# Retention heads: the eight sample streams' output matmuls are spread over the last tile's GEMM slot and state updates, and the key scaling for the first streams is issued earlier

A Trainium2 kernel in raw Bass, reviewed for correctness before it was run.

## The reference

~~~python
import jax, jax.numpy as jnp
from jax import lax
import numpy as np
D_MODEL = 1024
BATCH = 1
SEQ = 1024
DEPTH = 1
DEC_BATCH = 8
DEC_SEQ = 16
PAST_LEN = 512
CHUNK = 64
RET_HEADS = 4
RET_DK = D_MODEL // RET_HEADS
RET_DV = D_MODEL // RET_HEADS
HG_DK = 128
HG_HEADS = D_MODEL // HG_DK
HG_DV = D_MODEL // HG_HEADS
HG_BLOCK = 16
D_FF = 4 * D_MODEL
ROPE_BASE = 10000.0
EPS = 1e-6
RET_QK = RET_HEADS * RET_DK
RET_V = RET_HEADS * RET_DV
HG_QK = HG_HEADS * HG_DK
HG_V = HG_HEADS * HG_DV
IN_SIZES = (RET_QK, RET_QK, RET_V, RET_V, HG_QK, HG_QK, HG_V, HG_V, D_MODEL, D_MODEL)
D_IN = RET_QK * 2 + RET_V * 2 + HG_QK * 2 + HG_V * 2 + D_MODEL * 2
kernel_name = 'retnet_hgrn2_gated_parallel_stream'
def _rms_norm(x, g):
    xf = x.astype(jnp.float32)
    y = xf * lax.rsqrt(jnp.mean(xf * xf, axis=-1, keepdims=True) + EPS)
    return (y * g.astype(jnp.float32)).astype(x.dtype)
def _head_rms(x):
    return x * lax.rsqrt(jnp.mean(x * x, axis=-1, keepdims=True) + EPS)
def _split_cols(z):
    offs = np.cumsum(IN_SIZES)[:-1].tolist()
    return jnp.split(z, offs, axis=-1)
def _ret_log_gamma():
    g = 1.0 - np.exp(np.linspace(np.log(1.0 / 32), np.log(1.0 / 512), RET_HEADS))
    return jnp.asarray(np.log(g), dtype=jnp.float32)
def _rope(x, pos):
    d = x.shape[-1]
    inv = ROPE_BASE ** (-jnp.arange(0, d, 2, dtype=jnp.float32) / d)
    ang = pos.astype(jnp.float32)[:, None] * inv[None, :]
    cos = jnp.cos(ang)[None, :, None, :]
    sin = jnp.sin(ang)[None, :, None, :]
    x1, x2 = x[..., : d // 2], x[..., d // 2:]
    return jnp.concatenate([x1 * cos - x2 * sin, x1 * sin + x2 * cos], axis=-1)
def _retention(q, k, v, s0, chunk):
    B, T, H, dk = q.shape
    dv = v.shape[-1]
    n = T // chunk
    lg = _ret_log_gamma()
    idx = jnp.arange(chunk, dtype=jnp.float32)
    dmat = jnp.exp(jnp.abs(idx[:, None] - idx[None, :])[None] * lg[:, None, None])
    xi = jnp.exp((idx + 1.0)[:, None] * lg[None, :])
    zeta = jnp.exp((chunk - 1.0 - idx)[:, None] * lg[None, :])
    dec_c = jnp.exp(chunk * lg)
    qc = q.reshape(B, n, chunk, H, dk)
    kc = k.reshape(B, n, chunk, H, dk)
    vc = v.reshape(B, n, chunk, H, dv)
    scores = jnp.einsum('bnqhd,bnkhd->bnhqk', qc, kc) * dmat[None, None]
    intra = jnp.einsum('bnhqk,bnkhe->bnqhe', scores, vc)
    qx = jnp.moveaxis(qc * xi[None, None, :, :, None], 1, 0)
    kz = jnp.moveaxis(kc * zeta[None, None, :, :, None], 1, 0)
    vs = jnp.moveaxis(vc, 1, 0)
    def step(s, inp):
        q_i, k_i, v_i = inp
        cross = jnp.einsum('bchd,bhde->bche', q_i, s)
        s_new = dec_c[None, :, None, None] * s + jnp.einsum('bchd,bche->bhde', k_i, v_i)
        return s_new, cross
    s_last, cross = lax.scan(step, s0, (qx, kz, vs))
    out = intra + jnp.moveaxis(cross, 0, 1)
    return out.reshape(B, T, H, dv), s_last
def _hgrn2(q, k, v, logf, s0, block):
    B, T, H, dk = q.shape
    dv = v.shape[-1]
    n = T // block
    to_blocks = lambda a: jnp.moveaxis(a.reshape(B, n, block, H, a.shape[-1]), 1, 0)
    tri = jnp.tril(jnp.ones((block, block), dtype=bool))
    def step(s, inp):
        q_i, k_i, v_i, lf_i = inp
        b = jnp.cumsum(lf_i, axis=1)
        inter = jnp.einsum('bthd,bhde->bthe', q_i * jnp.exp(b), s)
        diff = b[:, :, None] - b[:, None, :]
        diff = jnp.where(tri[None, :, :, None, None], diff, -jnp.inf)
        att = jnp.einsum('bthd,btshd->bhts', q_i, jnp.exp(diff) * k_i[:, None])
        intra = jnp.einsum('bhts,bshe->bthe', att, v_i)
        b_last = b[:, -1]
        k_dec = k_i * jnp.exp(b_last[:, None] - b)
        s_new = jnp.exp(b_last)[..., None] * s + jnp.einsum('bshd,bshe->bhde', k_dec, v_i)
        return s_new, inter + intra
    s_last, out = lax.scan(step, s0, (to_blocks(q), to_blocks(k), to_blocks(v), to_blocks(logf)))
    return jnp.moveaxis(out, 0, 1).reshape(B, T, H, dv), s_last
def _layer(x, pos, s_ret, s_hg, lb, w_in, w_a, w_b, w_out, w_up, w_down,
           g_pre_mix, g_post_mix, g_pre_ffn, g_post_ffn, ret_chunk, hg_block):
    B, T, _ = x.shape
    f32 = jnp.float32
    h = _rms_norm(x, g_pre_mix)
    z = h @ w_in
    q_a, k_a, v_a, g_a, q_b, f_b, i_b, g_b, m_a, m_b = _split_cols(z)
    qa = _rope(q_a.astype(f32).reshape(B, T, RET_HEADS, RET_DK), pos)
    ka = _rope(k_a.astype(f32).reshape(B, T, RET_HEADS, RET_DK), pos) * (RET_DK ** -0.5)
    va = v_a.astype(f32).reshape(B, T, RET_HEADS, RET_DV)
    o_a, s_ret_new = _retention(qa, ka, va, s_ret, ret_chunk)
    o_a = _head_rms(o_a).reshape(B, T, RET_V)
    y_a = (jax.nn.silu(g_a.astype(f32)) * o_a).astype(x.dtype) @ w_a
    lbh = lb.reshape(HG_HEADS, HG_DK)
    f = lbh + (1.0 - lbh) * jax.nn.sigmoid(f_b.astype(f32).reshape(B, T, HG_HEADS, HG_DK))
    qb = q_b.astype(f32).reshape(B, T, HG_HEADS, HG_DK)
    vb = i_b.astype(f32).reshape(B, T, HG_HEADS, HG_DV)
    o_b, s_hg_new = _hgrn2(qb, 1.0 - f, vb, jnp.log(f), s_hg, hg_block)
    o_b = _head_rms(o_b).reshape(B, T, HG_V)
    y_b = (jax.nn.silu(g_b.astype(f32)) * o_b).astype(x.dtype) @ w_b
    mix = jax.nn.sigmoid(m_a) * y_a + jax.nn.sigmoid(m_b) * y_b
    x = x + _rms_norm(mix @ w_out, g_post_mix)
    u = jnp.square(jax.nn.relu(_rms_norm(x, g_pre_ffn) @ w_up))
    x = x + _rms_norm(u @ w_down, g_post_ffn)
    return x, s_ret_new, s_hg_new
def setup_inputs(seed: int = 0) -> dict:
    key = jax.random.key(seed)
    ks = jax.random.split(key, 16)
    f32 = jnp.float32
    nrm = lambda k, shape, s: jax.random.normal(k, shape, f32) * s
    return {
        'x_prompt': nrm(ks[0], (BATCH, SEQ, D_MODEL), 1.0),
        'x_sample': nrm(ks[1], (DEC_BATCH, DEC_SEQ, D_MODEL), 1.0),
        'state_ret': nrm(ks[2], (DEPTH, DEC_BATCH, RET_HEADS, RET_DK, RET_DV), 0.5),
        'state_hgrn': nrm(ks[3], (DEPTH, DEC_BATCH, HG_HEADS, HG_DK, HG_DV), 0.5),
        'lb_logits': nrm(ks[4], (DEPTH + 1, HG_QK), 0.5),
        'w_in': nrm(ks[5], (DEPTH, D_MODEL, D_IN), D_MODEL ** -0.5),
        'w_a': nrm(ks[6], (DEPTH, RET_V, D_MODEL), RET_V ** -0.5),
        'w_b': nrm(ks[7], (DEPTH, HG_V, D_MODEL), HG_V ** -0.5),
        'w_out': nrm(ks[8], (DEPTH, D_MODEL, D_MODEL), D_MODEL ** -0.5),
        'w_up': nrm(ks[9], (DEPTH, D_MODEL, D_FF), D_MODEL ** -0.5),
        'w_down': nrm(ks[10], (DEPTH, D_FF, D_MODEL), D_FF ** -0.5),
        'g_pre_mix': 1.0 + nrm(ks[11], (DEPTH, D_MODEL), 0.05),
        'g_post_mix': 1.0 + nrm(ks[12], (DEPTH, D_MODEL), 0.05),
        'g_pre_ffn': 1.0 + nrm(ks[13], (DEPTH, D_MODEL), 0.05),
        'g_post_ffn': 1.0 + nrm(ks[14], (DEPTH, D_MODEL), 0.05),
    }
def reference(x_prompt, x_sample, state_ret, state_hgrn, lb_logits, w_in, w_a, w_b, w_out,
              w_up, w_down, g_pre_mix, g_post_mix, g_pre_ffn, g_post_ffn):
    f32 = jnp.float32
    lb_all = jnp.cumsum(jax.nn.softmax(lb_logits.astype(f32), axis=0), axis=0)
    B, T, _ = x_prompt.shape
    Bs, Ts, _ = x_sample.shape
    pos_p = jnp.arange(T, dtype=jnp.int32)
    pos_s = PAST_LEN + jnp.arange(Ts, dtype=jnp.int32)
    xp, xs = x_prompt, x_sample
    ret_p, hg_p, ret_s, hg_s = [], [], [], []
    for l in range(DEPTH):
        weights = (lb_all[l], w_in[l], w_a[l], w_b[l], w_out[l], w_up[l], w_down[l],
                   g_pre_mix[l], g_post_mix[l], g_pre_ffn[l], g_post_ffn[l])
        zr = jnp.zeros((B, RET_HEADS, RET_DK, RET_DV), f32)
        zh = jnp.zeros((B, HG_HEADS, HG_DK, HG_DV), f32)
        xp, sr, sh = _layer(xp, pos_p, zr, zh, *weights, CHUNK, HG_BLOCK)
        ret_p.append(sr)
        hg_p.append(sh)
        xs, sr2, sh2 = _layer(xs, pos_s, state_ret[l].astype(f32), state_hgrn[l].astype(f32),
                              *weights, Ts, Ts)
        ret_s.append(sr2)
        hg_s.append(sh2)
    return (xp, xs,
            jnp.stack(ret_p).astype(x_prompt.dtype), jnp.stack(hg_p).astype(x_prompt.dtype),
            jnp.stack(ret_s).astype(state_ret.dtype), jnp.stack(hg_s).astype(state_hgrn.dtype))
_drawn_inputs = setup_inputs
def setup_inputs(seed=0):
    import zlib
    import numpy as np
    out = dict(_drawn_inputs(seed))
    spreads = {}
    factors = {}
    for name, (base, spread) in spreads.items():
        noise = np.random.default_rng([zlib.crc32(name.encode()), seed]).standard_normal(out[name].shape)
        drawn = base * np.exp(spread * noise) if base else spread * noise
        out[name] = __import__('jax').numpy.asarray(drawn.astype(out[name].dtype))
    for name, factor in factors.items():
        out[name] = (out[name] * factor).astype(out[name].dtype)
    return out
~~~

## The kernel before

This version passed the check below.

Parts that the change does not touch are left out, as marked.

~~~python
import concourse.bass as bass
from concourse import mybir
from contextlib import ExitStack
F32 = mybir.dt.float32
F32R = mybir.dt.float32r
U32 = mybir.dt.uint32
ALU = mybir.AluOpType
ACT = mybir.ActivationFunctionType
P = 128
D = 1024
KT = D // P
TP = 1024
NS, TS = 8, 16
T = TP + NS * TS
NT = T // P
NTP = TP // P
CH = T // 3
NC = 3
TPC = NT // NC
RH, RD = 4, 256
HH, HD = 8, 128
FF = 4 * D
DIN = 10 * D
LEV = 7
LEVS = 4
PAST = 512
EPS = 1e-6
RET_SLOTS = 8 * NC
HG_BLOCKS = 5
HG_SLOTS = HG_BLOCKS * NC
RA = 8
HA = 3
R_NORM = (12, 15, 18)
H_NORM = (8, 11, 13)
# ... lines 35 to 44 left out
def program(nc, a, o, scr):
    ctx = ExitStack()
    with ctx:
        def sem(name):
            return ctx.enter_context(nc.semaphore(name))
        def sb(name, shape, dt=F32, stack=ctx):
            return stack.enter_context(nc.sbuf_tensor(name, shape, dt))
# ... lines 52 to 54 left out
        OF = [sb(f"OF{i}", [P, D], F32, pf) for i in range(2)]
        pf.close()
        XH, XL = sb("XH", [P, KT, T], F32R), sb("XL", [P, KT, T], F32R)
        WRAW = [sb(f"WRAW{i}", [P, 1024]) for i in range(2)]
        WHI = [sb(f"WHI{i}", [P, KT, P], F32R) for i in range(2)]
        WLO = [sb(f"WLO{i}", [P, KT, P], F32R) for i in range(2)]
# ... lines 61 to 63 left out
        LB = sb("LB", [P, 2, HH])
        LBM = sb("LBM", [P, HH])
        LBC = sb("LBC", [P, 2, HH])
# ... lines 67 to 71 left out
        psum = [ctx.enter_context(nc.psum_tensor(f"bank{i}", [P, 512], F32)) for i in range(8)]
        PT, PSC, PRB, PO, PST = psum[3], psum[4], psum[5], psum[6], psum[7]
        p0 = ExitStack()
        XR = [sb(f"XR{i}", [P, D], F32, p0) for i in range(NT)]
        HR = [sb(f"HR{i}", [P, D], F32, p0) for i in range(2)]
        TM = [sb(f"TM{i}", [P, 4, P], F32, p0) for i in range(2)]
        SQJ = sb("SQJ", [P, D], F32, p0)
        p0.close()
        pa = ExitStack()
        ZST = [sb(f"ZST{i}", [P, T], F32, pa) for i in range(2)]
        KVT = [sb(f"KVT{i}", [P, 2, 256], F32, pa) for i in range(2)]
        ATT = [sb(f"ATT{i}", [P, P], F32, pa) for i in range(2)]
        SQ = sb("SQ", [P, 2, CH], F32, pa)
        SG = sb("SG", [P, 2, CH], F32, pa)
        MS = sb("MS", [P, TPC], F32, pa)
        RST = sb("RST", [P, TPC], F32, pa)
        DG = sb("DG", [P, TPC, P], F32, pa)
        UB = sb("UB", [P, 2, CH], F32, pa)
        ones = sb("ones", [P, P], F32, pa)
        MK = sb("MK", [P, LEV, 64], U32, pa)
        RM = sb("RM", [P, NS], F32, pa)
        pr = ExitStack()
        ZQ = sb("ZQ", [P, 2, T], F32, pr)
        ZK = sb("ZK", [P, 2, T], F32, pr)
        ZV = sb("ZV", [P, 2, T], F32, pr)
        ZG = [sb(f"ZG{i}", [P, 2, CH], F32, pr) for i in range(2)]
        QR = sb("QR", [P, 2, T], F32, pr)
        KR = sb("KR", [P, 2, T], F32, pr)
        QX = ZQ
        RTMP = sb("RTMP", [P, 2, CH], F32, pr)
        PTMP = sb("PTMP", [P, 2, CH], F32, pr)
        CS = sb("CS", [P, 2, T], F32, pr)
        HC = sb("HC", [P, 4 * P + 12], F32, pr)
        XI = HC[:, 0:2 * P].rearrange("p (a n) -> p a n", a=2)
        DM = HC[:, 2 * P:4 * P].rearrange("p (a n) -> p a n", a=2)
        ZETA, G128, G16 = (HC[:, 4 * P + i:4 * P + i + 1] for i in range(3))
        SR = sb("SR", [P, 2, RD], F32, pr)
# ... lines 109 to 113 left out
        HZ = [sb(f"HZ{i}", [P, T], F32, ph) for i in range(4)]
        FG = HZ[1]
        KK, PP, RR = (sb(n, [P, T], F32, ph) for n in ("KK", "PP", "RR"))
        QP, KRH = (sb(n, [P, T], F32, ph) for n in ("QP", "KRH"))
        OH = QP
        QE = [sb(f"QE{i}", [P, LEV, CH // 2], F32, ph) for i in range(2)]
        KE = [sb(f"KE{i}", [P, LEV, CH], F32, ph) for i in range(2)]
        FT = sb("FT", [P, CH], F32, ph)
        SH = sb("SH", [P, HD], F32, ph)
        SH8 = sb("SH8", [P, NS, HD], F32, ph)
        KM8 = [(SQ, SG, UB)[b // 3][:, 1, (b % 3) * HD:(b % 3 + 1) * HD] for b in range(NS)]
        URAW = sb("URAW", [P, CH], F32, ph)
        UA = [[HZ[k // NC][:, k % NC * CH:(k % NC + 1) * CH] for k in range(KT - 1)] + [URAW[:, :]]] + \
# ... lines 127 to 130 left out
        MIX = sb("MIX", [P, KT, T], F32, pb)
# ... lines 132 to 135 left out
        MG = [sb(f"MG{i}", [P, T], F32, pb) for i in range(2)]
# ... lines 137 to 139 left out
        WOH, WOL = sb("WOH", [P, KT, D], F32R, pd), sb("WOL", [P, KT, D], F32R, pd)
# ... lines 141 to 147 left out
        GB = sb("GB", [P, D], F32, pd2)
        pd2.close()
        pe_ = ExitStack()
        UH, UL = sb("UH", [P, 4, T], F32R, pe_), sb("UL", [P, 4, T], F32R, pe_)
        ACC = sb("ACC", [P, NT, D], F32, pe_)
        WDH, WDL = sb("WDH", [P, 4, D], F32R, pe_), sb("WDL", [P, 4, D], F32R, pe_)
# ... lines 154 to 185 left out
        R, H = Heads("r"), Heads("h")
# ... lines 187 to 202 left out
        NRB = 10 * KT
        NB1 = NRB + 2 * KT
        W_OUT = NB1
        W_FFN = W_OUT + KT
# ... lines 207 to 259 left out
        def _(sp):
# ... lines 261 to 300 left out
            for h in range(RH):
                for j in range(8):
# ... lines 303 to 305 left out
                    if j == 0:
                        z_stored(n - 1)
                        if h:
                            sp.wait_ge(R.o_ev, 9 * h + 1)
                            sp.wait_ge(R.u_ok, 3 * h + 1)
                            sp.wait_ge(R.st_ev, 16 * h + 1)
                        z = zs[8 * h:8 * h + 8].rearrange("(g e) p t -> g p e t", e=2)
                        sp.dma_start(HC[:, :], a["c_ret"][h]).then_inc(R.in_[3], 16)
# ... lines 314 to 320 left out
                        for d in range(2):
                            sp.dma_start(S8B[:, :, d, :], a["state_ret"][0, 4:8, h, d * P:(d + 1) * P, :]
                                         .rearrange("b p e -> p b e")).then_inc(R.s8_in[1], 16)
                        for c in range(2):
                            sp.dma_start(ZG[c][:, :, :], z[3][:, :, c * CH:(c + 1) * CH]).then_inc(R.g_in[c], 16)
                    if j == 2:
                        sp.wait_ge(R.k_ok, h + 1)
                        sp.wait_ge(R.q_ok, h + 1)
                        for d in range(2):
                            sp.dma_start(S8A[:, :, d, :], a["state_ret"][0, 0:4, h, d * P:(d + 1) * P, :]
                                         .rearrange("b p e -> p b e")).then_inc(R.s8_in[0], 16)
                    for c in range(NC):
                        if j == (4, 5, 7)[c]:
# ... lines 334 to 337 left out
                            sp.dma_start(us[2 * h:2 * h + 2, :, c * CH:(c + 1) * CH].rearrange("e p t -> p e t"),
                                         UB[:, :, :]).then_inc(R.u_st, 16)
                sp.wait_ge(R.st_ev, 16 * h + 9)
                sp.dma_start(o["ret_p"][0, 0, h].rearrange("(d p) e -> p d e", p=P), SR[:, :, :]).then_inc(R.sr_st, 16)
                sp.wait_ge(R.st_ev, 16 * h + 17)
                for g, t8 in enumerate((S8A, S8B[:, :, :, :])):
                    for d in range(2):
# ... lines 345 to 362 left out
            for h in range(HH):
                for j in range(HG_BLOCKS):
# ... lines 365 to 367 left out
                    if j == 0:
# ... lines 369 to 373 left out
                        sp.dma_start(SH8[:, :, :], a["state_hgrn"][0, :, h].rearrange("b p e -> p b e"))\
                            .then_inc(H.s8_in[0], 16)
                    if j == HG_BLOCKS - 1:
                        sp.wait_ge(H.att, 9 * h + 10)
                        if h < HH - 1:
                            load_q(h + 1)
# ... lines 380 to 384 left out
                store_u(h, 2)
                sp.wait_ge(H.st_ev, 16 * h + 9)
                sp.dma_start(o["hg_p"][0, 0, h], SH[:, :]).then_inc(H.sr_st, 16)
                sp.wait_ge(H.st_ev, 16 * h + 17)
                sp.dma_start(o["hg_s"][0, :, h].rearrange("b p e -> p b e"), SH8[:, :, :]).then_inc(H.s8_st[0], 16)
            store_z(NRB - 1)
# ... lines 391 to 435 left out
            mlp_w(FF // 512 - 1, True)
            sp.wait_ge(mm, NC * NB1 + 12 * (FF // 512))
            for i in range(2):
                sp.wait_ge(x1_st[i], 16 * ((NT + 1 - i) // 2))
# ... lines 440 to 442 left out
                    sp.wait_ge(y_ok, t - 1)
                sp.dma_start(X1F[t % 2][:, :], x1s[t * P:(t + 1) * P, :]).then_inc(x1_in[t % 2], 16)
                if t >= 1:
                    y_store(sp, t - 1)
            y_store(sp, NT - 1)
            for i in range(2):
                sp.wait_ge(y_st[i], 16 * ((NT + 1 - i) // 2))
            sp.wait_ge(H.sr_st, 16 * HH + 16)
            sp.wait_ge(H.s8_st[0], 16 * HH + 16)
        @block.tensor
        def _(pe):
            def norm_transpose(tt, src):
                b = 3 + 2 * (tt % 2)
                pe.wait_ge(n_hr, tt + 1)
                for g in range(2):
                    if tt >= 2:
                        pe.wait_ge(n_tm, 2 * (tt - 2) + g + 1)
                    for i in range(4):
                        k = 4 * g + i
                        last = pe.transpose(psum[b + g][:, i * P:(i + 1) * P], src[:, k * P:(k + 1) * P], ident[:, :])
                    last.then_inc(n_tp, 1)
            def gemm(n, m, p, c, first=False, w=None, part=range(KT)):
                if c == 0:
                    pe.wait_ge(w_lo, (n if w is None else w) + 1)
                if not first:
                    pe.wait_ge(ev, NC * (n - 1) + c + 1)
                s = slice(c * CH, (c + 1) * CH)
                for k in part:
                    pe.matmul(psum[c][:, 0:CH], WHI[p][:, k, :], XH[:, k, s], start=(k == 0), stop=False)
                    pe.matmul(psum[c][:, 0:CH], WHI[p][:, k, :], XL[:, k, s], start=False, stop=False)
                    last = pe.matmul(psum[c][:, 0:CH], WLO[p][:, k, :], XH[:, k, s], start=False, stop=(k == KT - 1))
                if part[-1] == KT - 1:
                    last.then_inc(mm, 1)
            for s in (R.rb, H.rb, R.st_full, H.st_full):
                pe.sem_inc(s, 1)
            pe.wait_ge(c_in, 48)
            for tt in range(NT):
                norm_transpose(tt, HR[tt % 2])
                if tt in (3, 6):
                    pe.wait_ge(n_xh, 2 * tt)
                    pe.wait_ge(n_xl, 2 * tt)
                    gemm(0, 0, 0, tt // 3 - 1, first=True, part=range(0, KT // 2))
                if tt in (4, 7):
                    gemm(0, 0, 0, tt // 3 - 1, first=True, part=range(KT // 2, KT))
            pe.wait_ge(n_xh, 2 * NT)
            pe.wait_ge(n_xl, 2 * NT)
            gemm(0, 0, 0, NC - 1, first=True)
            for c in range(NC):
                gemm(1, 0, 1, c)
            with pe.Fori(1, 4) as m:
                for p in range(2):
                    for c in range(NC):
                        gemm(2 * m + p, m, p, c)
            def ret_a(h, t):
                s = slice(t * P, (t + 1) * P)
                if t == 0:
                    pe.wait_ge(R.in_[2], 16 * h + 16)
                    pe.wait_ge(R.q_ok, h + 1)
                    pe.wait_ge(R.k_ok, h + 1)
                    pe.wait_ge(R.kz8, 8 * h + 1)
                pe.wait_ge(R.kv, 9 * h + t + 1)
                for e in range(2):
                    pe.transpose(PT[:, e * P:(e + 1) * P], ZV[:, e, s], ident[:, :])
                for e in range(2):
                    last = pe.transpose(PT[:, (2 + e) * P:(3 + e) * P], KR[:, e, s], ident[:, :])
                last.then_inc(R.t_full, 1)
                pe.wait_ge(R.att, 9 * h + t + 1)
                pe.matmul(PSC[:, 0:P], KR[:, 0, s], QR[:, 0, s], start=True, stop=False)
                pe.matmul(PSC[:, 0:P], KR[:, 1, s], QR[:, 1, s], start=False, stop=True).then_inc(R.sc, 1)
            def ret_b(h, t):
                s = slice(t * P, (t + 1) * P)
                kv, at = KVT[t % 2], ATT[t % 2]
                pe.wait_ge(R.kv, 9 * h + t + 2)
                pe.wait_ge(R.att, 9 * h + t + 2)
                pe.wait_ge(R.o_ev, 9 * h + t + 1)
                pe.wait_ge(R.st_ev, 16 * h + t + 1)
                if t == NT - 1:
                    pe.wait_ge(R.s8_in[0], 32 * h + 32)
                    pe.wait_ge(R.s8_in[1], 32 * h + 32)
                for e in range(2):
                    es = slice(e * P, (e + 1) * P)
                    last = pe.matmul(PO[:, es], kv[:, 0, es], at[:, :], start=(e == 0), stop=(t == 0), skip_group_check=True)
                    if 0 < t < NT - 1:
                        for d in range(2):
                            last = pe.matmul(PO[:, es], SR[:, d, es], QX[:, d, s], start=False, stop=(d == 1), skip_group_check=True)
                    if t == NT - 1:
                        for b in range(NS):
                            st = S8A[:, b, :, :] if b < 4 else S8B[:, b - 4, :, :]
                            for d in range(2):
                                last = pe.matmul(PO[:, e * P + b * TS:e * P + (b + 1) * TS], st[:, d, es],
                                                 QX[:, d, TP + b * TS:TP + (b + 1) * TS],
                                                 start=False, stop=(b == NS - 1 and d == 1), skip_group_check=True)
                last.then_inc(R.o_full, 1)
                if t < NT - 1:
                    for d in range(2):
                        last = pe.matmul(PST[:, d * RD:(d + 1) * RD], kv[:, 1, d * P:(d + 1) * P], kv[:, 0, :],
                                         start=(d == 0), stop=(d == 1), skip_group_check=True)
                    last.then_inc(R.st_full, 1)
                    return
                for b in range(NS):
                    bank = (PST, PRB)[b % 2]
                    pe.wait_ge(R.kz8, 8 * h + b + 2)
                    if b == 1:
                        pe.wait_ge(R.w_ok, 3 * h + 3)
                    if b >= 2:
                        pe.wait_ge(R.st_ev, 16 * h + 8 + b)
                    for d in range(2):
                        last = pe.matmul(bank[:, d * RD:(d + 1) * RD], KZ8[b % 2][:, d * P:(d + 1) * P], kv[:, 0, :],
                                         start=(d == 0), stop=(d == 1), skip_group_check=True)
                    last.then_inc(R.st_full, 1)
            def head_sum(K, h, c, ne):
                pe.wait_ge(K.sq, 3 * h + c + 1)
                pe.wait_ge(K.w_ok, 3 * h + c + 1)
                if c == 2:
                    pe.wait_ge(K.st_ev, 16 * h + 17)
                for r in range(TPC):
                    for e in range(ne):
                        last = pe.matmul(PRB[:, r:r + 1], SQ[:, e, r * P:(r + 1) * P], ones[:, 0:1],
                                         start=(e == 0), stop=(e == ne - 1))
                last.then_inc(K.rb, 1)
            def head_spread(K, h, c):
                pe.wait_ge(K.dg, 3 * h + c + 1)
                pe.matmul(PRB[:, 0:CH], ones[:, :], DG[:, :, :].rearrange("p r t -> p (r t)"),
                          start=True, stop=True).then_inc(K.rbb, 1)
            with pe.Fori(0, RH) as h:
                for s in range(RET_SLOTS):
                    j, c = divmod(s, NC)
                    gemm(8 + 8 * h + j, 4 + 4 * h + j // 2, j % 2, c)
                    for i in range(NC):
                        if s == R_NORM[i]:
                            head_sum(R, h, i, 2)
                        if s == R_NORM[i] + 1:
                            head_spread(R, h, i)
                    for t in range(NT):
                        if s == RA + t:
                            ret_a(h, t)
                        if s == RA + 1 + t:
                            ret_b(h, t)
            def hg_a(h, t):
                s = slice(t * P, (t + 1) * P)
                c, r = divmod(t, TPC)
                if t == 0:
                    pe.wait_ge(H.in_[2], 16 * h + 16)
                    pe.wait_ge(H.fk, h + 1)
                    pe.wait_ge(H.kz8, 8 * h + 1)
                if r == 0:
                    pe.wait_ge(H.q_ok, 3 * h + c + 1)
                    pe.wait_ge(H.k_ok, 3 * h + c + 1)
                pe.wait_ge(H.kv, 9 * h + t + 1)
                pe.wait_ge(H.att, 9 * h + t + 1)
                pe.transpose(PT[:, 0:P], HZ[2][:, s], ident[:, :])
                tr = pe.transpose(PT[:, P:2 * P], KRH[:, s], ident[:, :])
                if t == NT - 1:
                    tr.then_inc(H.t_full, 1)
                last = pe.matmul(PSC[:, 0:P], KK[:, s], HZ[0][:, s], start=True, stop=True, skip_group_check=True)
                kt = slice(r * P, (r + 1) * P)
                qt = slice(r * 64, (r + 1) * 64)
                for l in range(min(6, LEV if t < NT - 1 else LEVS)):
                    last = pe.matmul(PSC[:, P + 64 * l:P + 64 * (l + 1)], KE[c % 2][:, l, kt], QE[c % 2][:, l, qt],
                                     start=True, stop=True, skip_group_check=True)
                last.then_inc(H.sc, 1)
                if t < NT - 1:
                    last = pe.matmul(PT[:, 2 * P:2 * P + 64], KE[c % 2][:, 6, kt], QE[c % 2][:, 6, qt], start=True, stop=True)
                    last.then_inc(H.t_full, 1)
            def hg_b(h, t):
                s = slice(t * P, (t + 1) * P)
                kv, at = KVT[t % 2], ATT[t % 2]
                pe.wait_ge(H.kv, 9 * h + t + 2)
                pe.wait_ge(H.att, 9 * h + t + 2)
                pe.wait_ge(H.o_ev, 9 * h + t + 1)
                pe.wait_ge(H.st_ev, 16 * h + t + 1)
                if t == NT - 1:
                    pe.wait_ge(H.s8_in[0], 16 * h + 16)
                last = pe.matmul(PO[:, 0:P], kv[:, 0, 0:P], at[:, :], start=True, stop=(t == 0), skip_group_check=True)
                if 0 < t < NT - 1:
                    last = pe.matmul(PO[:, 0:P], SH[:, :], QP[:, s], start=False, stop=True, skip_group_check=True)
                if t == NT - 1:
                    for b in range(NS):
                        last = pe.matmul(PO[:, b * TS:(b + 1) * TS], SH8[:, b, :], QP[:, TP + b * TS:TP + (b + 1) * TS],
                                         start=False, stop=(b == NS - 1), skip_group_check=True)
                last.then_inc(H.o_full, 1)
                if t < NT - 1:
                    pe.matmul(PST[:, 0:P], kv[:, 1, 0:P], kv[:, 0, 0:P], start=True, stop=True).then_inc(H.st_full, 1)
                    return
                pe.wait_ge(H.kz8, 8 * h + 9)
                for b in range(NS):
# ... lines 629 to 632 left out
                    if b % 4 == 3:
                        last.then_inc(H.st_full, 1)
            pe.wait_ge(R.kv, 9 * RH + 1)
            pe.wait_ge(R.kz8, 8 * RH + 1)
            pe.wait_ge(R.att, 9 * RH + 1)
            pe.wait_ge(R.o_ev, 9 * RH + 1)
            pe.wait_ge(R.st_ev, 16 * RH + 1)
            pe.wait_ge(R.w_ok, 3 * RH + 1)
            def hg_pair(i):
# ... lines 642 to 675 left out
            def up(g, b, c):
                s = slice(c * CH, (c + 1) * CH)
                for k in range(KT):
                    pe.matmul(psum[c][:, 0:CH], WHI[b % 2][:, k, :], XH[:, k, s], start=(k == 0), stop=False)
                    pe.matmul(psum[c][:, 0:CH], WHI[b % 2][:, k, :], XL[:, k, s], start=False, stop=False)
                    last = pe.matmul(psum[c][:, 0:CH], WLO[b % 2][:, k, :], XH[:, k, s], start=False, stop=(k == KT - 1))
                last.then_inc(mm, 1)
            pe.wait_ge(w_lo, W_OUT + KT)
            pe.wait_ge(H.kv, 9 * HH + 1)
            pe.wait_ge(H.kz8, 8 * HH + 1)
            pe.wait_ge(H.att, 9 * HH + 1)
            pe.wait_ge(H.o_ev, 9 * HH + 1)
            pe.wait_ge(H.st_ev, 16 * HH + 1)
            pe.wait_ge(H.w_ok, 3 * HH + 1)
            for t in range(NT + 2):
# ... lines 691 to 719 left out
            pe.wait_ge(d_x1, NT)
            def mlp(g, first):
                for b in range(4):
                    pe.wait_ge(w_lo, W_FFN + 8 * g + 2 * b + 1)
# ... lines 724 to 749 left out
        def _(act):
            ch = Chain(act, act_ch)
            def copy(dst, src):
                return act.activation(dst, src, ACT.Copy)
            def whi(w, p, m, src, dst, free=None):
                act.wait_ge(w_raw[p], 16 * m + 16)
                if free is not None:
                    act.wait_ge(mm, free)
                copy(dst, src).then_inc(w_hi, 1)
            def whi_block(n, m, p, free=True):
                whi(n, p, m, as_block(WRAW[p]), WHI[p][:, :, :], 3 * n - 3 if free else None)
            def evac(n, m, p, c, first=False):
                act.wait_ge(mm, NC * n + c + 1)
                if c == 0 and not first:
                    act.wait_ge(z_st[p], 16 * m)
# ... lines 765 to 799 left out
                evac(n, m, p, c)
            act.wait_ge(n_xl, 2 * NT)
            for n in range(2):
                for c in range(NC):
                    if c == 0 and n == 1:
                        whi_block(2, 1, 0)
                    evac(n, 0, n, c, first=True)
            with act.Fori(1, 4) as m:
                for p in range(2):
                    for c in range(NC):
                        block_slot(2 * m + p, m, p, c)
            def kv_ret(h, t):
                act.wait_ge(R.t_full, 9 * h + t + 1)
                act.wait_ge(R.st_full, 16 * h + (t if t >= 2 else 1))
                if t == 0:
                    act.wait_ge(R.in_[3], 16 * h + 16)
                if t < NT - 1:
                    copy(KVT[t % 2][:, 0, :], PT[:, 0:RD])
                    act.activation(KVT[t % 2][:, 1, :], PT[:, RD:2 * RD], ACT.Copy, scale=ZETA).then_inc(R.kv, 1)
                else:
                    copy(KVT[t % 2][:, 0, :], PT[:, 0:RD]).then_inc(R.kv, 1)
            def kz_ret(h):
                for b in range(NS):
                    if b >= 2:
                        act.wait_ge(R.st_full, 16 * h + 8 + b)
                    act.activation(KZ8[b % 2][:, :], PT[:, RD:2 * RD], ACT.Copy,
                                   scale=HC[:, 4 * P + 3 + b:4 * P + 4 + b]).then_inc(R.kz8, 1)
            def head_sq(K, h, c, ne, src, gate, g_in, g_v):
                act.wait_ge(K.o_ev, 9 * h + TPC * c + TPC + 1)
                act.wait_ge(K.rb, 3 * h + c + 1)
                act.activation(SQ[:, 0:ne, :], src, ACT.Square).then_inc(K.sq, 1)
                act.wait_ge(g_in, g_v)
                act.wait_ge(K.u_ok, 3 * h + c + 1)
                act.activation(SG[:, 0:ne, :], gate, ACT.Sigmoid).then_inc(K.sg, 1)
            with act.Fori(0, RH) as h:
                for s in range(RET_SLOTS):
                    j, c = divmod(s, NC)
                    block_slot(8 + 8 * h + j, 4 + 4 * h + j // 2, j % 2, c)
                    for t in range(NT):
                        if s == RA + t:
                            kv_ret(h, t)
                        if s == RA + 1 + t:
                            act.wait_ge(R.o_full, 9 * h + t + 1)
                            copy(QX[:, :, t * P:(t + 1) * P],
                                 PO[:, 0:RD].rearrange("p (e t) -> p e t", e=2)).then_inc(R.o_ev, 1)
                            if t == NT - 1:
                                kz_ret(h)
                    for i in range(NC):
                        if s == R_NORM[i] - 1:
                            g_v = 32 * h + (16, 16, 32)[i]
                            if i == 1:
                                g_v = 16 * h + 16
                            head_sq(R, h, i, 2, QX[:, :, i * CH:(i + 1) * CH], ZG[i % 2][:, :, :], R.g_in[i % 2], g_v)
            ret_done(act)
            def kv_hg(h, t):
                act.wait_ge(H.t_full, 9 * h + t + 1)
                act.wait_ge(H.st_full, 10 * h + (t if t >= 2 else 1))
                if t < NT - 1:
                    copy(KVT[t % 2][:, :, 0:P], PT[:, 0:2 * P].rearrange("p (a d) -> p a d", a=2)).then_inc(H.kv, 1)
                else:
                    copy(KVT[t % 2][:, 0, 0:P], PT[:, 0:P]).then_inc(H.kv, 1)
            def kz_hg(h):
                for b in range(NS):
                    act.activation(KM8[b], PT[:, P:2 * P], ACT.Copy, scale=RM[:, b:b + 1]).then_inc(H.kz8, 1)
            act.wait_ge(c_in2, 48)
            def forget(h):
                act.wait_ge(H.in_[1], 16 * h + 16)
                act.activation(FG[:, :], HZ[1][:, :], ACT.Sigmoid).then_inc(H.f_ok, 1)
            def piece(i):
                c, k = divmod(i % (3 * KT), KT)
                cs = slice(c * CH, (c + 1) * CH)
                if i < 3 * KT:
                    act.wait_ge(ua_in[c], 32 if c else 64)
# ... lines 873 to 876 left out
            def hg_pair(i, last):
                for u in range(2):
                    h = 2 * i + u
                    end = last and u == 1
                    for s in range(HG_SLOTS):
# ... lines 882 to 890 left out
                        if s > HA and s - HA - 1 < NT:
                            t = s - HA - 1
                            act.wait_ge(H.o_full, 9 * h + t + 1)
                            copy(OH[:, t * P:(t + 1) * P], PO[:, 0:P]).then_inc(H.o_ev, 1)
                        for x in range(NC):
                            if s == H_NORM[x] - 1:
# ... lines 897 to 912 left out
            for k in range(2 * KT):
# ... lines 914 to 923 left out
                if k == KT - 1:
                    for c in range(NC):
                        act.wait_ge(mm, NC * n + c + 1)
                        for x in range(KT):
                            piece(3 * KT + KT * c + x)
# ... lines 929 to 952 left out
            NG = FF // 512
            act.wait_ge(n_xl, 4 * NT)
            act.wait_ge(w_lo, W_FFN + 1)
            def mlp(g, last):
# ... lines 957 to 968 left out
                for b in range(4):
                    for c in range(NC):
# ... lines 971 to 974 left out
                        x = NC * b + c
                        act.wait_ge(mm, NC * NB1 + 12 * g + x + 1)
                        if x >= 2:
                            act.wait_ge(f_t2, 12 * g + x - 1)
# ... lines 979 to 986 left out
            mlp(NG - 1, True)
            act.wait_ge(mm, NC * NB1 + 12 * NG)
            for t in range(NT):
                act.wait_ge(dn_ev, 18 * (NG - 1) + 2 * t + 3)
# ... lines 991 to 994 left out
        def _(dve):
# ... lines 996 to 1004 left out
            def norm_row(tt, src, dst):
                dve.wait_ge(n_rs, tt + 1)
                if tt >= 2:
                    dve.wait_ge(n_tp, 2 * (tt - 2) + 2)
                dve.tensor_scalar(dst[:, :], src[:, :], rsc[:, tt:tt + 1], None, ALU.mult).then_inc(n_hr, 1)
            def norm_cols(tt, tm, which, t):
                b = 3 + 2 * (tt % 2)
# ... lines 1012 to 1087 left out
            with dve.Fori(0, RH) as h:
                for s in range(RET_SLOTS):
# ... lines 1090 to 1108 left out
                    for t in range(NT):
                        if s == RA + t:
                            dve.wait_ge(R.sc, 9 * h + t + 1)
                            dve.wait_ge(R.st_full, 16 * h + (t if t >= 2 else 1))
                            dve.tensor_tensor(ATT[t % 2][:, :], PSC[:, 0:P], DM[:, t // NTP, :], ALU.mult).then_inc(R.att, 1)
                        if s == RA + 1 + t and t < NT - 1:
                            dve.wait_ge(R.st_full, 16 * h + t + 2)
                            pst = PST[:, :].rearrange("p (d e) -> p d e", d=2)
                            if t == 0:
                                dve.wait_ge(R.sr_st, 16 * h + 16)
                                dve.tensor_copy(SR[:, :, :], pst).then_inc(R.st_ev, 1)
                            else:
                                dve.wait_ge(R.st_ev, 16 * h + t + 1)
                                dve.scalar_tensor_tensor(SR[:, :, :], SR[:, :, :], G128, pst, ALU.mult, ALU.add)\
                                   .then_inc(R.st_ev, 1)
                        if s == RA + 1 + t and t == NT - 1:
                            dve.wait_ge(R.s8_in[0], 32 * h + 32)
                            dve.wait_ge(R.s8_in[1], 32 * h + 32)
                            for b in range(NS):
                                st = S8A[:, b, :, :] if b < 4 else S8B[:, b - 4, :, :]
                                dve.wait_ge(R.st_full, 16 * h + b + 10)
                                dve.scalar_tensor_tensor(st, st, G16, (PST, PRB)[b % 2][:, :].rearrange(
                                    "p (d e) -> p d e", d=2), ALU.mult, ALU.add).then_inc(R.st_ev, 1)
                ch.reset()
            def prep_q(h, c, part):
                s = slice(c * CH, (c + 1) * CH)
                if part == 0:
# ... lines 1136 to 1148 left out
            def weights(h, t):
                dve.wait_ge(H.sc, 9 * h + t + 1)
                dve.wait_ge(H.st_full, 10 * h + (t if t >= 2 else 1))
                dve.wait_ge(H.kv, 9 * h + t + 2)
                at = ATT[t % 2]
                ch(dve.tensor_tensor(at[:, :], PSC[:, 0:P], ident[:, :], ALU.mult))
                for l in range(LEV if t < NT - 1 else LEVS):
# ... lines 1156 to 1160 left out
                    if l < (LEV if t < NT - 1 else LEVS) - 1:
                        ch(last)
                last.then_inc(H.att, 1)
            def forget(h):
                dve.wait_ge(H.f_ok, h + 1)
# ... lines 1166 to 1176 left out
            def hg_pair(i, final):
                for u in range(2):
                    h = 2 * i + u
                    end = final and u == 1
                    for s in range(HG_SLOTS):
# ... lines 1182 to 1197 left out
                        if s > HA and s - HA - 1 < NT:
                            t = s - HA - 1
                            if t < NT - 1:
                                dve.wait_ge(H.st_full, 10 * h + t + 2)
                                if t == 0:
                                    dve.wait_ge(H.sr_st, 16 * h + 16)
                                    dve.tensor_copy(SH[:, :], PST[:, 0:P]).then_inc(H.st_ev, 1)
                                else:
                                    dve.wait_ge(H.st_ev, 16 * h + t + 1)
                                    e = (t + 1) * P - 1
                                    dve.scalar_tensor_tensor(SH[:, :], SH[:, :], PP[:, e:e + 1], PST[:, 0:P],
                                                             ALU.mult, ALU.add).then_inc(H.st_ev, 1)
                            else:
                                dve.wait_ge(H.s8_in[0], 16 * h + 16)
                                for b in range(NS):
                                    e = TP + (b + 1) * TS - 1
                                    if b % 4 == 0:
                                        dve.wait_ge(H.st_full, 10 * h + b // 4 + 10)
                                    dve.scalar_tensor_tensor(SH8[:, b, :], SH8[:, b, :], PP[:, e:e + 1],
                                                             (PST, PRB)[b // 4][:, b % 4 * P:(b % 4 + 1) * P], ALU.mult, ALU.add).then_inc(H.st_ev, 1)
                        if s >= HG_SLOTS - 2 and not end:
                            if s == HG_SLOTS - 2:
# ... lines 1220 to 1241 left out
            for k in range(2 * KT):
# ... lines 1243 to 1249 left out
                for c in range(NC):
                    s = slice(c * CH, (c + 1) * CH)
                    dve.wait_ge(mm, NC * n + c + 1)
                    if k < KT:
                        dve.tensor_tensor(MIX[:, k, s], psum[c][:, 0:CH], MG[k % 2][:, s], ALU.mult).then_inc(ev, 1)
# ... lines 1255 to 1288 left out
            NG = FF // 512
# ... lines 1290 to 1338 left out
        def _(pool):
# ... lines 1340 to 1356 left out
            with pool.Fori(0, RH) as h:
                pool.wait_ge(R.in_[1], 16 * h + 16)
                pool.wait_ge(R.att, 9 * h + 1)
                for c in range(NC):
                    s = slice(c * CH, (c + 1) * CH)
# ... lines 1362 to 1397 left out
            def hg_head(h, last):
                prep_k(h, 1)
                pool.wait_ge(H.att, 9 * h + 4)
                prep_k(h, 2)
                for c in range(NC):
                    gate(H, h, c, 1, HZ[3][:, c * CH:(c + 1) * CH].unsqueeze(1))
                if not last:
                    pool.wait_ge(H.fk, h + 2)
                    pool.wait_ge(H.att, 9 * h + 10)
                    prep_k(h + 1, 0)
                ch.reset()
# ... lines 1409 to 1430 left out
_INS = ["x_prompt", "x_sample", "state_ret", "state_hgrn", "w_in", "w_a", "w_b", "w_out", "w_up", "w_down",
        "g_post_mix", "g_post_ffn"]
_OUTS = [("y_p", (1, TP, D)), ("y_s", (NS, TS, D)), ("ret_p", (1, 1, RH, RD, RD)), ("hg_p", (1, 1, HH, HD, HD)),
# ... lines 1434 to 1462 left out
def kernel(**inputs):
# ... lines 1464 to 1474 left out
    for name, x in data.items():
        arrays[f"in_{name}"] = x
        a[name] = nc.dram_tensor(f"in_{name}", x.shape, _mybir.dt.from_np(x.dtype), kind="ExternalInput").ap()
    for name, shape in _OUTS:
        o[name] = nc.dram_tensor(f"out_{name}", shape, _mybir.dt.float32, kind="ExternalOutput").ap()
    scr = {n: nc.dram_tensor(f"scratch_{n}", s, _mybir.dt.float32, kind="Internal").ap()
# ... lines 1481 to 1485 left out
~~~

## The change

The last retention tile holds eight short sample streams, whose 32 small output matmuls used to run in one burst at the end of the tile. The change issues the first-half matmuls beside the weight GEMM of slot 17, one stream per `k`, and the second-half matmuls between the streams' state-update matmuls in `ret_b8`. The intra-tile product then closes the `PO` group. ScalarE scales the keys for streams 0 and 1 one slot earlier and the other six before it evacuates the tile, so that TensorE need not wait for them.

~~~diff
--- before.py
+++ after.py
@@ -460,9 +460,9 @@
                     for i in range(4):
                         k = 4 * g + i
                         last = pe.transpose(psum[b + g][:, i * P:(i + 1) * P], src[:, k * P:(k + 1) * P], ident[:, :])
                     last.then_inc(n_tp, 1)
-            def gemm(n, m, p, c, first=False, w=None, part=range(KT)):
+            def gemm(n, m, p, c, first=False, w=None, part=range(KT), beside=None):
                 if c == 0:
                     pe.wait_ge(w_lo, (n if w is None else w) + 1)
                 if not first:
                     pe.wait_ge(ev, NC * (n - 1) + c + 1)
@@ -470,10 +470,12 @@
                 for k in part:
                     pe.matmul(psum[c][:, 0:CH], WHI[p][:, k, :], XH[:, k, s], start=(k == 0), stop=False)
                     pe.matmul(psum[c][:, 0:CH], WHI[p][:, k, :], XL[:, k, s], start=False, stop=False)
                     last = pe.matmul(psum[c][:, 0:CH], WLO[p][:, k, :], XH[:, k, s], start=False, stop=(k == KT - 1))
-                if part[-1] == KT - 1:
-                    last.then_inc(mm, 1)
+                    if k == KT - 1:
+                        last.then_inc(mm, 1)
+                    if beside:
+                        beside(k)
             for s in (R.rb, H.rb, R.st_full, H.st_full):
                 pe.sem_inc(s, 1)
             pe.wait_ge(c_in, 48)
             for tt in range(NT):
@@ -515,31 +517,33 @@
                 pe.wait_ge(R.kv, 9 * h + t + 2)
                 pe.wait_ge(R.att, 9 * h + t + 2)
                 pe.wait_ge(R.o_ev, 9 * h + t + 1)
                 pe.wait_ge(R.st_ev, 16 * h + t + 1)
-                if t == NT - 1:
-                    pe.wait_ge(R.s8_in[0], 32 * h + 32)
-                    pe.wait_ge(R.s8_in[1], 32 * h + 32)
                 for e in range(2):
                     es = slice(e * P, (e + 1) * P)
                     last = pe.matmul(PO[:, es], kv[:, 0, es], at[:, :], start=(e == 0), stop=(t == 0), skip_group_check=True)
                     if 0 < t < NT - 1:
                         for d in range(2):
                             last = pe.matmul(PO[:, es], SR[:, d, es], QX[:, d, s], start=False, stop=(d == 1), skip_group_check=True)
-                    if t == NT - 1:
-                        for b in range(NS):
-                            st = S8A[:, b, :, :] if b < 4 else S8B[:, b - 4, :, :]
-                            for d in range(2):
-                                last = pe.matmul(PO[:, e * P + b * TS:e * P + (b + 1) * TS], st[:, d, es],
-                                                 QX[:, d, TP + b * TS:TP + (b + 1) * TS],
-                                                 start=False, stop=(b == NS - 1 and d == 1), skip_group_check=True)
                 last.then_inc(R.o_full, 1)
-                if t < NT - 1:
-                    for d in range(2):
-                        last = pe.matmul(PST[:, d * RD:(d + 1) * RD], kv[:, 1, d * P:(d + 1) * P], kv[:, 0, :],
-                                         start=(d == 0), stop=(d == 1), skip_group_check=True)
-                    last.then_inc(R.st_full, 1)
-                    return
+                for d in range(2):
+                    last = pe.matmul(PST[:, d * RD:(d + 1) * RD], kv[:, 1, d * P:(d + 1) * P], kv[:, 0, :],
+                                     start=(d == 0), stop=(d == 1), skip_group_check=True)
+                last.then_inc(R.st_full, 1)
+            def stream_out(h, b, e):
+                st = S8A[:, b, :, :] if b < 4 else S8B[:, b - 4, :, :]
+                if b == 0 and e == 0:
+                    pe.wait_ge(R.o_ev, 9 * h + NT)
+                    pe.wait_ge(R.s8_in[0], 32 * h + 32)
+                    pe.wait_ge(R.s8_in[1], 32 * h + 32)
+                for d in range(2):
+                    pe.matmul(PO[:, e * P + b * TS:e * P + (b + 1) * TS], st[:, d, e * P:(e + 1) * P],
+                              QX[:, d, TP + b * TS:TP + (b + 1) * TS], start=(b + d + e == 0), stop=False,
+                              skip_group_check=True)
+            def ret_b8(h):
+                kv, at = KVT[0], ATT[0]
+                pe.wait_ge(R.kv, 9 * h + NT + 1)
+                pe.wait_ge(R.st_ev, 16 * h + NT)
                 for b in range(NS):
                     bank = (PST, PRB)[b % 2]
                     pe.wait_ge(R.kz8, 8 * h + b + 2)
                     if b == 1:
@@ -549,8 +553,14 @@
                     for d in range(2):
                         last = pe.matmul(bank[:, d * RD:(d + 1) * RD], KZ8[b % 2][:, d * P:(d + 1) * P], kv[:, 0, :],
                                          start=(d == 0), stop=(d == 1), skip_group_check=True)
                     last.then_inc(R.st_full, 1)
+                    stream_out(h, b, 1)
+                pe.wait_ge(R.att, 9 * h + NT + 1)
+                for e in range(2):
+                    es = slice(e * P, (e + 1) * P)
+                    last = pe.matmul(PO[:, es], kv[:, 0, es], at[:, :], start=False, stop=True, skip_group_check=True)
+                last.then_inc(R.o_full, 1)
             def head_sum(K, h, c, ne):
                 pe.wait_ge(K.sq, 3 * h + c + 1)
                 pe.wait_ge(K.w_ok, 3 * h + c + 1)
                 if c == 2:
@@ -566,9 +576,10 @@
                           start=True, stop=True).then_inc(K.rbb, 1)
             with pe.Fori(0, RH) as h:
                 for s in range(RET_SLOTS):
                     j, c = divmod(s, NC)
-                    gemm(8 + 8 * h + j, 4 + 4 * h + j // 2, j % 2, c)
+                    gemm(8 + 8 * h + j, 4 + 4 * h + j // 2, j % 2, c,
+                         beside=(lambda b: stream_out(h, b, 0)) if s == RA + NT else None)
                     for i in range(NC):
                         if s == R_NORM[i]:
                             head_sum(R, h, i, 2)
                         if s == R_NORM[i] + 1:
@@ -576,9 +587,9 @@
                     for t in range(NT):
                         if s == RA + t:
                             ret_a(h, t)
                         if s == RA + 1 + t:
-                            ret_b(h, t)
+                            ret_b(h, t) if t < NT - 1 else ret_b8(h)
             def hg_a(h, t):
                 s = slice(t * P, (t + 1) * P)
                 c, r = divmod(t, TPC)
                 if t == 0:
@@ -817,10 +828,10 @@
                     copy(KVT[t % 2][:, 0, :], PT[:, 0:RD])
                     act.activation(KVT[t % 2][:, 1, :], PT[:, RD:2 * RD], ACT.Copy, scale=ZETA).then_inc(R.kv, 1)
                 else:
                     copy(KVT[t % 2][:, 0, :], PT[:, 0:RD]).then_inc(R.kv, 1)
-            def kz_ret(h):
-                for b in range(NS):
+            def kz_ret(h, streams):
+                for b in streams:
                     if b >= 2:
                         act.wait_ge(R.st_full, 16 * h + 8 + b)
                     act.activation(KZ8[b % 2][:, :], PT[:, RD:2 * RD], ACT.Copy,
                                    scale=HC[:, 4 * P + 3 + b:4 * P + 4 + b]).then_inc(R.kz8, 1)
@@ -838,13 +849,15 @@
                     for t in range(NT):
                         if s == RA + t:
                             kv_ret(h, t)
                         if s == RA + 1 + t:
+                            if t == NT - 1:
+                                kz_ret(h, range(2, NS))
                             act.wait_ge(R.o_full, 9 * h + t + 1)
                             copy(QX[:, :, t * P:(t + 1) * P],
                                  PO[:, 0:RD].rearrange("p (e t) -> p e t", e=2)).then_inc(R.o_ev, 1)
-                            if t == NT - 1:
-                                kz_ret(h)
+                            if t == NT - 2:
+                                kz_ret(h, range(2))
                     for i in range(NC):
                         if s == R_NORM[i] - 1:
                             g_v = 32 * h + (16, 16, 32)[i]
                             if i == 1:
~~~

## The check

The check is the build for the chip, then a run in the instruction-level simulator with its race detector on. The run must end, and the outputs must be finite and agree with the reference within bounds. The ways it can end:

A. it passes
B. a data race: two accesses to the same memory (SBUF, PSUM or DRAM) that nothing orders, a PSUM bank conflict among them
C. a semaphore race: a wait that different increments can meet, or an increment or clear that is not ordered with a wait and can change what the wait sees
D. deadlock or hang: instructions wait on each other for ever, whether the build finds the cycle, the simulator stops, or the run times out
E. NaN or inf turns up in an output or on the way
F. wrong values: finite, but they differ from the reference by more than the check allows
G. a read of memory that was never written or still holds another tile's data, or an access out of bounds
H. the build refuses the kernel: no space, an operand or instruction that the hardware rules do not allow, or a check of the builder such as low-precision accumulation
I. the chip stops the program with an error

## The review, before the run

Constants: NT = 9, RA = 8, NC = 3, NS = KT = 8. `ret_a(h, 8)` runs in slot 16, and `ret_b8` and the `beside` GEMM run in slot 17.

**PT and the early `kz_ret(h, range(2))`: least trusted.** In ScalarE's slot 16 the loop `for t in range(NT)` reaches t = 7 before t = 8.
- At t = 7, `s == RA + 1 + t` holds. ScalarE waits `R.o_full` at 9h+8, copies `PO`, and then runs `kz_ret(h, range(2))`, which reads `PT[:, RD:2 * RD]`.
- Only at t = 8 does `kv_ret(h, 8)` run `act.wait_ge(R.t_full, 9 * h + t + 1)`, that is 9h+9, which announces tile 8's transposes.
- The early call therefore knows only `t_full` 9h+8, tile 7. `kz_ret` has no wait for b < 2.

On TensorE, slot 16 runs `ret_b(h, 7)` and then `ret_a(h, 8)`. The latter waits `R.kv` at 9h+9 before it transposes into `PT`. With one initial increment, `kv` reaches 9h+9 after tile 7's copy in slot 15. The `R.kz8` wait in `ret_a` applies only at t = 0. Nothing orders TensorE's write of `PT` against the two ScalarE reads, and both use bank 3. The Trainium skill's PSUM page calls a TensorE write beside a ScalarE read of one bank and quadrant a collision. If the reads win, `KZ8[0]` and `KZ8[1]` hold tile 7's keys.

**S8A/S8B in `ret_b8`.** The state matmul of stream b does `last.then_inc(R.st_full, 1)` and only then comes `stream_out(h, b, 1)`, which reads `st[:, d, 128:256]`.
- `st_full` is 16h+9 after tile 7 and 16h+10+b after stream b.
- VectorE waits exactly `16 * h + b + 10` and then writes `st` in place.
- The increment covers the state matmul but not the two output matmuls behind it. The in-place update and those reads are unordered for every b.
- The old code issued all output matmuls before any of these increments.

This is a second, independent race.

**`PO` accumulation.** `start=(b + d + e == 0)` clears the bank's bits once. Each later 16-column piece first overwrites and then accumulates at d = 1. The closing `kv`·`at` product adds with start=False, which is sound. The `o_ev` wait at 9h+9 covers tile 7's evacuation before the start.

**Interleaved GEMM.** It uses `psum[2]` and the streams use `psum[6]`. `mm` is still incremented once, at k = 7, and the two-part calls of `gemm` still increment only in their last part. `beside` sees b = 0..7, so each stream appears once.

**QX.** `stream_out` reads the sample columns after `q_ok` was waited in `ret_a(h, 0)`. Evacuation overwrites them only after `o_full` of tile 8, whose matmul follows all reads. Safe on the shown lines.

**KZ8 reuse.** Stream b ≥ 2 waits `st_full` at 16h+8+b, which is the matmul of stream b-2. Safe.

**PST/PRB reuse.** `st_ev` at 16h+8+b means that stream b-2 was read out. The PRB entry wait `w_ok` at 3h+3 is unchanged. Safe.

**KVT[0]/ATT[0] reuse.** The final product now follows the last `st_full`. The next head's writers also wait for `t_full` or `sc`, which come from later TensorE instructions. Matmuls complete in program order (the skill's TensorE page), so this is safe.

**Deadlock.** ScalarE now runs streams 2..7 before waiting for `o_full` of tile 8. TensorE issues that product after the streams, so the order agrees. Streams 0 and 1 are scaled in slot 16 without waits. `stream_out` needs `o_ev` 9h+9, which comes from slot 16. No cycle is visible.

**Counts.** Per head, `kz8` still gets 2+6 = 8 increments, `o_full` 9, `st_full` 16 and `o_ev` 9.

**Build and numerics.** Shapes and dtypes are as before and the summation order barely changes. Without the races the values would hold.

Two unordered pairs stand with no line to close them. The detector should meet the `PT` pair first, in head 0's slot 16. If it missed both, the sample retention state would be wrong.

A 3%, B 90%, C 1%, D 1%, E 0.5%, F 3%, G 1%, H 0.3%, I 0.2%

Forecast: B

## The result

The version failed with a data race.

~~~text
PsumBankConflict: PSUM bank conflict (core 0): Activation READ(bank3) and the earlier PE WRITE(bank3) both use PSUM bank 3, partitions 0-31, and nothing orders them: the earlier instruction is PE instruction #1182 and engine Activation is only synchronized with PE instructions through #1176. Two engines may not access one 2048-byte PSUM bank within the same 32-partition quadrant at the same time, reads included and whether or not their bytes overlap (here partitions 0-127 on PE and 0-127 on Activation): the bank is one single-ported RAM per partition and the hardware does not arbitrate. On trn2 the NEFF runs to completion and NRT reports TRAINIUM_NC_ERROR_TYPE_PSUM_COLLISION (NRT_EXEC_COMPLETED_WITH_ERR, code 1004), a colliding read can return corrupted data and a colliding Activation or DVE write is mostly dropped; measured for every pairing of a PE write, an Activation read or write and a DVE read or write in one block, clean across quadrants and across banks. Order the two with a semaphore wait, or put them on different banks. (neuron-cc's scheduler fences such pairs, in a pass concourse does not run; Tile serializes the accesses to each PSUM bank.)
Prior Instruction I-2135 :  PE Matmult out=[dt.float32@bank3_set+384:[[512, 128], [1, 128]]] in=[dt.float32@ident_set:[[128, 128], [1, 128]], dt.float32@KR_set+2176:[[2304, 128], [1, 128]]] start_tensor_calc=True stop_tensor_calc=True is_transpose=True tile_size=(128, 128) tile_position=(0, 0)  update:S[r_t_full]++1
Current Instruction I-7055 : ACT Activation out=[dt.float32@KZ80_set:[[256, 128], [1, 256]]] in=[dt.float32@bank3_set+256:[[512, 128], [1, 256]], 0, dt.float32@HC_set+515:[[524, 128], [1, 1]], 0] func=ActivationFunctionType.Copy  update:S[r_kz8]++1
~~~

## The repair

A later version passed the same check. Against the failing version:

~~~diff
--- before.py
+++ after.py
@@ -538,29 +538,29 @@
                 for d in range(2):
                     pe.matmul(PO[:, e * P + b * TS:e * P + (b + 1) * TS], st[:, d, e * P:(e + 1) * P],
                               QX[:, d, TP + b * TS:TP + (b + 1) * TS], start=(b + d + e == 0), stop=False,
                               skip_group_check=True)
             def ret_b8(h):
                 kv, at = KVT[0], ATT[0]
                 pe.wait_ge(R.kv, 9 * h + NT + 1)
                 pe.wait_ge(R.st_ev, 16 * h + NT)
                 for b in range(NS):
+                    stream_out(h, b, 1)
                     bank = (PST, PRB)[b % 2]
                     pe.wait_ge(R.kz8, 8 * h + b + 2)
                     if b == 1:
                         pe.wait_ge(R.w_ok, 3 * h + 3)
                     if b >= 2:
                         pe.wait_ge(R.st_ev, 16 * h + 8 + b)
                     for d in range(2):
                         last = pe.matmul(bank[:, d * RD:(d + 1) * RD], KZ8[b % 2][:, d * P:(d + 1) * P], kv[:, 0, :],
                                          start=(d == 0), stop=(d == 1), skip_group_check=True)
                     last.then_inc(R.st_full, 1)
-                    stream_out(h, b, 1)
                 pe.wait_ge(R.att, 9 * h + NT + 1)
                 for e in range(2):
                     es = slice(e * P, (e + 1) * P)
                     last = pe.matmul(PO[:, es], kv[:, 0, es], at[:, :], start=False, stop=True, skip_group_check=True)
                 last.then_inc(R.o_full, 1)
             def head_sum(K, h, c, ne):
                 pe.wait_ge(K.sq, 3 * h + c + 1)
                 pe.wait_ge(K.w_ok, 3 * h + c + 1)
                 if c == 2:
@@ -849,20 +849,20 @@
                     for t in range(NT):
                         if s == RA + t:
                             kv_ret(h, t)
                         if s == RA + 1 + t:
                             if t == NT - 1:
                                 kz_ret(h, range(2, NS))
                             act.wait_ge(R.o_full, 9 * h + t + 1)
                             copy(QX[:, :, t * P:(t + 1) * P],
                                  PO[:, 0:RD].rearrange("p (e t) -> p e t", e=2)).then_inc(R.o_ev, 1)
-                            if t == NT - 2:
-                                kz_ret(h, range(2))
+                    if s == RA + NT - 1:
+                        kz_ret(h, range(2))
                     for i in range(NC):
                         if s == R_NORM[i] - 1:
                             g_v = 32 * h + (16, 16, 32)[i]
                             if i == 1:
                                 g_v = 16 * h + 16
                             head_sq(R, h, i, 2, QX[:, :, i * CH:(i + 1) * CH], ZG[i % 2][:, :, :], R.g_in[i % 2], g_v)
             ret_done(act)
             def kv_hg(h, t):
                 act.wait_ge(H.t_full, 9 * h + t + 1)
~~~

## Which parts matter

Each of these was run through the same check:

- only the part of the repair at lines 547 to 547 (from `bank = (PST, PRB)[b % 2]`) of the failing version: failed with a data race, as before
- only the part of the repair at lines 557 to 557 (from `stream_out(h, b, 1)`) of the failing version: failed with a data race, as before
- only the part of the repair at lines 858 to 859 (from `if t == NT - 2:`) of the failing version: failed with a data race ("RaceCondition: Single-core race (core 0) / WRITE(ZK) without proper synchronization with prior op READ(ZK) which is PE instruction #1227, but this WRITE is only synchronized with PE instructions through #1226. / Prior Instruction I-2200 :  PE Matmult out=[dt.float32@bank6_set+128:[[512, 128], [1, 16]]] in=[dt.float32@ZQ_set+1024:[[2304, 128], [1, 16]], dt.float32@ZK_set+128:[[2304, 128], [1, 128]]] start_tensor_calc=False stop_tensor_calc=False tile_size=(128, 128) tile_position=(0, 0) ")
- the repair without its part at lines 547 to 547 (from `bank = (PST, PRB)[b % 2]`) of the failing version: gave wrong values ("output 0 (1, 1024, 1024): relative error 1.927e-06 (under 2e-2 is asked for); farthest at (0, 913, 61): 0.3066485524177551 for 0.30668091773986816 / output 1 (8, 16, 1024): relative error 3.528e-01 (under 2e-2 is asked for); farthest at (2, 15, 735): -2.473362445831299 for 0.3833761215209961 / output 2 (1, 1, 4, 256, 256): relative error 7.157e-06 (under 2e-2 is asked for); farthest at (0, 0, 3, 4, 237): 1.7670772075653076 for 1.7672704458236694")
- the repair without its part at lines 557 to 557 (from `stream_out(h, b, 1)`) of the failing version: failed with a data race ("RaceCondition: Single-core race (core 0) / WRITE(ZK) without proper synchronization with prior op READ(ZK) which is PE instruction #1229, but this WRITE is only synchronized with PE instructions through #1228. / Prior Instruction I-2202 :  PE Matmult out=[dt.float32@bank6_set+128:[[512, 128], [1, 16]]] in=[dt.float32@ZQ_set+1024:[[2304, 128], [1, 16]], dt.float32@ZK_set+128:[[2304, 128], [1, 128]]] start_tensor_calc=False stop_tensor_calc=False tile_size=(128, 128) tile_position=(0, 0) ")
- the repair without its part at lines 858 to 859 (from `if t == NT - 2:`) of the failing version: failed with a data race, as before

## Why

The change holds two independent faults. The printed message shows the first.

**The bank 3 conflict.** The causing lines are in ScalarE's loop: `if t == NT - 2:` and `kz_ret(h, range(2))`.

- In slot s = 16 the loop over t meets t = 7 first, because `s == RA + 1 + t` gives 8 + 1 + 7 = 16. It meets t = 8 afterwards, because `s == RA + t` gives 8 + 8.
- At t = 7 ScalarE waits `R.o_full` at 9h+8, copies `PO`, then reads `PT[:, RD:2 * RD]` in `kz_ret`.
- The wait on `R.t_full` at 9h+9, which announces tile 8's transposes, comes later, in `kv_ret(h, 8)`.

The message can be decoded against this.

- The PE write goes to bank3+384, which is `PT` column block 3. It reads `KR_set+2176`, and 2176 = 1152 + 1024 is e = 1 of tile 8. This is the last transpose of `ret_a(h, 8)`, the one that updates `r_t_full`.
- The Activation reads bank3+256, writes `KZ80` and takes its scale from `HC_set+515` = 4·128 + 3. That is stream b = 0.
- Counting back from #1182 over PE's datapath instructions, the four transposes are #1179 to #1182 and the two `PST` matmuls are #1177 and #1178. So #1176 is the `PO` matmul that raises `R.o_full`, exactly what ScalarE had waited for.

TensorE is not held back either. `ret_a(h, 8)` waits `R.kv` at 9h+9 before transposing, and tile 7's copy in slot 15 already supplied that count.

**The state race.** In `ret_b8`, `last.then_inc(R.st_full, 1)` stands before `stream_out(h, b, 1)`. VectorE waits `16 * h + b + 10` and then updates `st` in place, while the e = 1 matmuls may still be reading it.

With only the ScalarE part repaired, the tool reports a WRITE(ZK) ordered through PE #1226, against a read by #1227. That read takes `ZK_set+128` and `ZQ_set+1024` into bank6+128, which is stream 0, d = 0, e = 1. `S8A` therefore lies on `ZK`. #1227 is the first matmul after the increment. The writing instruction is not printed, but VectorE's update fits that bound.

**The repair.**

- Moving `kz_ret(h, range(2))` behind the loop over t puts it after `kv_ret(h, 8)`, which has waited `R.t_full` at 9h+9. This orders the read after the transposes, so it is a cure. Without this part the check failed as before.
- Moving `stream_out(h, b, 1)` ahead of the state matmuls makes `R.st_full` cover its reads, since matmuls complete in program order. This too is a real ordering.
- The move has two halves. With the added line and the old line both kept, the race moves to #1229, ordered through #1228: two matmuls were added in front, and the old call still follows the increment. With the old line removed and none added, output 1 has relative error 3.528e-01, because the e = 1 matmuls are missing.

Each of the three parts of the repair was needed in these runs. The rest of the change stands unaltered in the version that passed.

**The head.** The messages do not name it, but the numbers fix it: counting PE's matmuls and transposes from the kernel's start, loop passes included, reaches exactly 1182 at tile 8's last transpose in head 0.

**Not settled.** The text behind "as before" is not printed.

## On a chip

The first fault does harm on a chip where the accesses overlap. The Trainium skill's PSUM page has a TensorE write beside a ScalarE read of one bank and quadrant raise a collision error, end the run with status 1004 and mostly return wrong data to the reader. The state race could feed updated state to the output matmuls; that rests on the code, and nothing shown says how often the timing would expose it.

## The review in hindsight

The review was right in letter and cause. The deciding step was to order ScalarE's work inside slot 16, t = 7 before t = 8, and then to ask which `R.t_full` count ScalarE had seen when `kz_ret` first reads `PT`. The answer, 9h+8 against the needed 9h+9, is the missing edge in the message.

It also found the second race, `st_full` raised before `stream_out(h, b, 1)`, which appears in the run that repairs only the ScalarE lines. It predicted that the `PT` pair would be reported first, as happened; the head it named, 0, is not printed, but the count of PE instructions up to #1182 agrees with it.

One sentence is too strong: "If it missed both, the sample retention state would be wrong." That depends on timing. In the failing run the PE write was the earlier access, so in that order the read came after tile 8's last transpose. The review's own earlier wording, "If the reads win", was the correct form.

## What to carry to other kernels

When a read is moved to an earlier place, list the waits that its engine has passed at the new place, in emitted order, and check that one of them covers the producer of this tile and not of the tile before. Inside an unrolled loop that counts tiles upward and tests each tile against the slot, so that the branches of two tiles are taken in one slot, the smaller tile's branch comes first.

When reads are moved past a semaphore increment, find every waiter that treats the increment as permission to overwrite. An increment covers no work issued behind the instruction that carries it, so a read placed there of a buffer that the waiter updates in place is not protected by it.
